# A change to a kernel

A Trainium2 kernel in raw Bass. Each change is traced through the code before it is run; then its result is given, and at the end why.

## The inputs

From the reference program:

~~~python
D_MODEL = 1024
BATCH = 1
SEQ = 128
DEPTH = 1
DEC_BATCH = 1
DEC_SEQ = 256
PAST_LEN = 128
GRID_W = 64
POOL_WIDTH = 512
POOL_GROUPS = 4
POOL_GROUP_DIM = POOL_WIDTH // POOL_GROUPS
POOL_WINDOWS = (2, 4, 8, 16)
MLSTM_HEADS = 4
MLSTM_HEAD_DIM = 128
MLSTM_WIDTH = MLSTM_HEADS * MLSTM_HEAD_DIM
MIX_WIDTH = POOL_WIDTH + MLSTM_WIDTH
N_DIR = 2
GATE_COLS = N_DIR * 2 * MLSTM_HEADS
IN_COLS = POOL_WIDTH + 4 * MLSTM_WIDTH + GATE_COLS
CHUNK = 64
N_EXPERTS = 64
TOP_K = 6
N_EXPERT_GROUPS = 8
TOPK_GROUPS = 4
EXPERT_DIM = 256
SHARED_DIM = 256
ROUTED_SCALE = 2.5
N_MOD = 6
EPS = 1e-6
kernel_name = "hybrid_pool_mlstm_moe_flow_step"
_drawn_inputs = setup_inputs
def setup_inputs(seed: int = 0) -> dict:
    key = jax.random.key(seed)
    ks = jax.random.split(key, 26)
    D = D_MODEL
    H, Dh = MLSTM_HEADS, MLSTM_HEAD_DIM
    def nrm(k, shape, s):
        return jax.random.normal(k, shape, jnp.float32) * s
    def gain(k):
        return 1.0 + nrm(k, (DEPTH, D), 0.05)
    b_i = nrm(ks[0], (DEPTH, N_DIR, 1, H), 0.1)
    b_f = 3.0 + 3.0 * jax.random.uniform(ks[1], (DEPTH, N_DIR, 1, H), jnp.float32)
    return {
        "x_prompt": nrm(ks[2], (BATCH, SEQ, D), 1.0),
        "x_sample": nrm(ks[3], (DEC_BATCH, DEC_SEQ, D), 1.0),
        "state_C": nrm(ks[4], (DEC_BATCH, DEPTH, N_DIR, H, Dh, Dh), 0.3),
        "state_n": nrm(ks[5], (DEC_BATCH, DEPTH, N_DIR, H, Dh), 0.3),
        "state_m": nrm(ks[6], (DEC_BATCH, DEPTH, N_DIR, H), 1.0),
        "c": nrm(ks[7], (DEC_BATCH, D), 1.0),
        "c_ctx": nrm(ks[8], (D,), 1.0),
        "w_ada": nrm(ks[9], (DEPTH, D, N_MOD * D), 0.5 * D ** -0.5),
        "b_ada": nrm(ks[10], (DEPTH, N_MOD * D), 0.1),
        "g_pre_mix": gain(ks[11]),
        "w_in": nrm(ks[12], (DEPTH, D, IN_COLS), D ** -0.5),
        "b_gate": jnp.concatenate([b_i, b_f], axis=2),
        "w_pool": nrm(ks[13], (DEPTH, POOL_GROUPS, POOL_GROUP_DIM, POOL_GROUP_DIM), POOL_GROUP_DIM ** -0.5),
        "pool_scale": 1.0 + nrm(ks[14], (DEPTH, POOL_WIDTH), 0.1),
        "w_out": nrm(ks[15], (DEPTH, MIX_WIDTH, D), MIX_WIDTH ** -0.5),
        "g_post_mix": gain(ks[16]),
        "g_pre_ffn": gain(ks[17]),
        "w_router": nrm(ks[18], (DEPTH, D, N_EXPERTS), D ** -0.5),
        "b_router": nrm(ks[19], (DEPTH, N_EXPERTS), 0.01),
        "w_expert_gu": nrm(ks[20], (DEPTH, N_EXPERTS, D, 2 * EXPERT_DIM), D ** -0.5),
        "w_expert_down": nrm(ks[21], (DEPTH, N_EXPERTS, EXPERT_DIM, D), EXPERT_DIM ** -0.5),
        "w_shared_gu": nrm(ks[22], (DEPTH, D, 2 * SHARED_DIM), D ** -0.5),
        "w_shared_down": nrm(ks[23], (DEPTH, SHARED_DIM, D), SHARED_DIM ** -0.5),
        "g_post_ffn": gain(ks[24]),
    }
def setup_inputs(seed=0):
    import zlib
    import numpy as np
    out = dict(_drawn_inputs(seed))
    spreads = {}
    factors = {'g_post_ffn': 4.048}
    for name, (base, spread) in spreads.items():
        noise = np.random.default_rng([zlib.crc32(name.encode()), seed]).standard_normal(out[name].shape)
        drawn = base * np.exp(spread * noise) if base else spread * noise
        out[name] = __import__('jax').numpy.asarray(drawn.astype(out[name].dtype))
    for name, factor in factors.items():
        out[name] = (out[name] * factor).astype(out[name].dtype)
    return out
~~~

## The kernel

This version passes the check below. Parts that the changes do not touch are left out, as marked.

~~~python
from contextlib import ExitStack
import numpy as np
import concourse.bass as bass
from concourse import mybir
P = 128
D = 1024
NC = D // P
T_CTX, T_LAT = 128, 256
T = T_CTX + T_LAT
NT = T // P
GRID_W = 64
WINDOWS = (2, 4, 8, 16)
H = 4
DH = 128
DV = DH + 1
MW = H * DH
NE = 64
NG = 8
TOPK = 6
TOPG = 4
F = 256
CAP = 64
EPS = 1e-6
ROUTED_SCALE = 2.5
NEG = -1e30
# ... lines 26 to 35 stand in the diff
ROUNDS = -(-(T - BLOCK) // CAP)
N_OVER = (T * TOPK) // (BLOCK + 1) + 1
N_OVER += -N_OVER % 4
N_TAB = NE + N_OVER + 2
# ... lines 40 to 45 left out
def plan():
# ... lines 47 to 63 left out
    for g in groups:
        first, made = 0, []
# ... lines 66 to 69 left out
        assert first == 4
        out.append(made)
    return out
# ... lines 73 to 83 stand in the diff
ALU = mybir.AluOpType
ACT = mybir.ActivationFunctionType
# ... lines 86 to 90 left out
C_IOTA = C_MASK + 2 * P
# ... lines 92 to 123 left out
class Chain:
    def __init__(self, engine, semaphore, count=0):
        self.engine, self.semaphore, self.count = engine, semaphore, count
# ... lines 127 to 129 left out
    def wait(self):
        self.engine.wait_ge(self.semaphore, self.count)
# ... lines 132 to 134 left out
def build_layer(nc, t_in, t_out):
    with ExitStack() as ctx:
        cursor = [(nc.sbuf_base + 31) // 32 * 32]
        def at(name, shape, offset, dt=F32):
            return nc.alloc_sbuf_tensor_at(name, shape, dt, offset=offset)
# ... lines 140 to 145 left out
        def region(nbytes):
            o = cursor[0]
            cursor[0] += nbytes
            return o
# ... lines 150 to 161 stand in the diff
        hT = place("hT", [P, NC, T])
        w_hi = [at(f"w_hi{k}", [P, NC // 2, MW], tail[k], F32R) for k in range(2)]
# ... lines 164 to 166 left out
        onehotT = [at(f"onehotT{b}", [P, NT, P], cursor[0] + 1536 * b, F32R) for b in range(2)]
        sil = at("sil", [P, F], cursor[0] + 3072)
# ... lines 169 to 180 stand in the diff
        table_e = at("table_e", [1, N_TAB + 2], cursor[0], I32)
        sil_s = at("sil_s", [P, F], cursor[0])
# ... lines 183 to 188 stand in the diff
        ones = const[:, C_ONES:C_ONES + P]
        iota = const[:, C_IOTA:C_IOTA + P]
# ... lines 191 to 206 left out
        e_t = [at("e0", [P, 4, P], BC + 15104), at("e1", [P, 4, P], BC + 17152)]
        p_t = [at("p0", [P, 4, P], BC + 19200), at("p1", [P, 4, P], BC + 21248)]
        dT = [at("dT0", [P, T], BC + 15104), at("dT1", [P, T], BC + 17152)]
# ... lines 210 to 222 stand in the diff
        u_tok = at("u_tok", [P, NT, MW], Z)
        hsum = at("hsum", [P, NT, MW], Z)
# ... lines 225 to 236 left out
        sel = at("sel", [P, 2, 32], BC + 23296)
        ada_acc = {4: at("ada_acc4", [P, 2, 512], Z), 5: at("ada_acc5", [P, 2, 512], Z + 4096),
                   6: at("ada_acc6", [P, 2, 512], BC + 10240), 7: at("ada_acc7", [P, 2, 512], Z),
# ... lines 240 to 274 stand in the diff
        rden = small[:, 9:12]
        wsum = small[:, 12:15]
# ... lines 277 to 283 left out
        psum = ctx.enter_context(nc.psum_tensor("psum", [P, 8 * 512], F32))
        def bank(b, a=0, z=512):
            return psum[:, 512 * b + a:512 * b + z]
# ... lines 287 to 289 left out
        gu_in = [sem(f"gu_in{s}") for s in range(SLOTS)]
        dn_in = [sem(f"dn_in{s}") for s in range(SLOTS)]
        gu_used = [sem(f"gu_used{s}") for s in range(SLOTS)]
        dn_used = [sem(f"dn_used{s}") for s in range(SLOTS)]
        out_sem, m_out = sem("out_sem"), sem("m_out")
        dve_own, act_own = sem("dve_own"), sem("act_own")
# ... lines 296 to 316 left out
        wo_done, msq, tn_ready, x1_ready, xsq, hp_ready, hi_ready, lo_ready = (
            sem("wo_done"), sem("msq"), sem("tn_ready"), sem("x1_ready"), sem("xsq"), sem("hp_ready"),
            sem("hi_ready"), sem("lo_ready"))
        h2T_done, h2T_ready = sem("h2T_done"), sem("h2T_ready")
        logit_done, prob_ready, emask_ready, pos_done, item_ready, tab_done, tab_ready = (
            sem("logit_done"), sem("prob_ready"), sem("emask_ready"), sem("pos_done"), sem("item_ready"),
            sem("tab_done"), sem("tab_ready"))
        beaten_ready, rank_done, order_item_ready, order_done, order_ready = (
            sem("beaten_ready"), sem("rank_done"), sem("order_item_ready"), sem("order_done"), sem("order_ready"))
# ... lines 326 to 329 left out
        oh_ready, slots_done, wsl_ready = sem("oh_ready"), sem("slots_done"), sem("wsl_ready")
        hgT_done, hgT_ready, ident_ready = sem("hgT_done"), sem("hgT_ready"), sem("ident_ready")
        iota_ready, x_saved, x_back = sem("iota_ready"), sem("x_saved"), sem("x_back")
        ohT_ready, yhi_ready, y_ready = sem("ohT_ready"), sem("yhi_ready"), sem("y_ready")
        grow2_ready, gate_out, gate_rows_in, total_done, fsq, y_out = (
            sem("grow2_ready"), sem("gate_out"), sem("gate_rows_in"), sem("total_done"),
            sem("fsq"), sem("y_out"))
        mod_dram = nc.dram_tensor("mod_rows", [2, 12, 512], F32).ap()
        x_dram = nc.dram_tensor("x_mid", [P, NT, D], F32).ap()
        def rows_to_dram(engine, m, first, end, semaphore):
            engine.dma_start(mod_dram[m, first:end, :].rearrange("i (j x) -> j i x", j=4), modrow[m:m + 97:32, first:end, :])\
                .then_inc(semaphore, 16)
        def row_from_dram(engine, dst, m, first, semaphore):
# ... lines 343 to 349 left out
        w_egu = t_in["w_expert_gu"][0].rearrange("e (p c) n -> e p c n", c=NC)
        w_edn = t_in["w_expert_down"][0].rearrange("e (p j) n -> e p j n", j=2)
        COL = {"u": 0, "q": MW, "k": 2 * MW, "v": 3 * MW, "o": 4 * MW}
# ... lines 353 to 360 stand in the diff
                return w_ada[:, :, 512 * i:512 * (i + 1)]
            if name[0] == "w":
                i = int(name[1:])
                return w_out[:, :, 512 * i:512 * (i + 1)]
            if name == "s":
# ... lines 366 to 379 stand in the diff
            else:
                engine.wait_ge(z_done, n + 1 - sum(m < n for m in ends))
# ... lines 382 to 387 left out
        SPLIT = [(w, half) for w in ("q", "k", "v", "o", "u", "w0", "w1") for half in range(2)]
        PARTS = ((0, 2), (2, 4), (4, 8))
        def half_free(engine, k):
            if k >= 2:
                w, half = SPLIT[k - 2]
                if half == 0:
                    engine.wait_ge(half_used, k // 2)
                else:
# ... lines 396 to 402 stand in the diff
                .then_inc(w_lo_ready, 1)
# ... lines 404 to 409 left out
        def natural(d, tile):
            if d == 0:
                return slice(P * tile, P * tile + P)
            first = T_CTX - 1 if tile == 0 else T - 1 - P * (tile - 1)
# ... lines 414 to 417 left out
        def products(t, n):
# ... lines 419 to 432 left out
            for qs in range(NT):
                mine = [b for b in range(4) if bl[b][1] == qs]
                for b in mine:
                    ins = t.matmul(bank(6, DV * qs, DV * (qs + 1)), pt[:, b, :], v1[:, bl[b][0], h, :],
# ... lines 437 to 451 stand in the diff
        block = ctx.enter_context(nc.Block())
        @block.sync
        def _(sp):
            for i in range(NT):
                src = t_in["x_prompt"][0] if i == 0 else t_in["x_sample"][0, P * (i - 1):P * i, :]
                sp.dma_start(x[:, i, :], src).then_inc(x_in, 16)
# ... lines 458 to 466 stand in the diff
                    continue
                sp.dma_start(w_gu[s][:, :, :], chunk_source(name)).then_inc(gu_in[s], 16)
# ... lines 469 to 507 stand in the diff
                over_pair(0, 0)
# ... lines 509 to 520 left out
            for i in range(NT):
                sp.wait_ge(y_out, i + 1)
                dst = t_out[0][0] if i == 0 else t_out[1][0, P * (i - 1):P * i, :]
                sp.dma_start(dst, x[:, i, :]).then_inc(out_sem, 16)
            sp.wait_ge(out_sem, 16 * (NT + 2))
            sp.wait_ge(m_out, 32)
        @block.scalar
        def _(a):
            own = Chain(a, act_own)
            a.wait_ge(zeroed, 1)
            for m, name in enumerate(("c_ctx", "c")):
                src = (t_in["c_ctx"] if m == 0 else t_in["c"][0]).rearrange("(p c) -> p c", c=NC)
                a.dma_start(ct[:, m, :], src).then_inc(ct_in, 16)
# ... lines 534 to 540 left out
            a.activation(sum_sq, sum_sq, ACT.Sqrt, bias=eps, scale=1.0 / D).then_inc(sq_ready, 1)
            def high(k):
                w, half = SPLIT[k]
                i = chunk[w]
# ... lines 545 to 553 stand in the diff
                for m, (lo, hi) in enumerate(((0, T_CTX), (T_CTX, T))):
# ... lines 555 to 581 left out
            def z_evac(n):
                w, i = z_units[n]
                wait_unit(a, n)
                if w == "q":
                    a.activation(qT[:, i, :], bank(z_bank(n), 0, T), ACT.Copy).then_inc(z_act, 1)
                elif w == "k":
                    a.activation(kT[:, i, :], bank(z_bank(n), 0, T), ACT.Copy, scale=DH ** -0.5).then_inc(z_act, 1)
# ... lines 589 to 651 left out
            def exponentials(n):
# ... lines 653 to 661 left out
                for b, (ks, qs) in enumerate(blocks(d)):
                    src = em[d][:, qs, :] if ks == qs else bank(4 + d, P * qs, P * qs + P)
# ... lines 664 to 697 left out
            def sh_silu(i):
# ... lines 699 to 704 left out
                a.activation(sil_s[:, :], bank(SH_BANK[i], 0, F), ACT.Silu).then_inc(silu_ready, 1)
# ... lines 706 to 708 left out
            a.dma_start(t_out[2][0, 0].rearrange("d h k v -> k (d h) v"), c0n[:, :, 0:DH]).then_inc(out_sem, 16)
            with nc.allow_non_contiguous_dma(reason="a few hundred single values"):
                a.dma_start(t_out[3][0, 0].rearrange("d h k -> k (d h)"),
                            c0n[:, :, DH:DV].rearrange("p r o -> p (r o)")).then_inc(out_sem, 16)
# ... lines 713 to 732 left out
            for i in range(NT):
                if i:
# ... lines 735 to 751 stand in the diff
            a.wait_ge(gate_out, 32)
            for k in range(GROUPS):
                s_last, loads = load_wait(first_load[k + 1] - 1)
# ... lines 755 to 759 left out
                y_high(s_last, loads)
                for b, c in chunks[4:]:
# ... lines 762 to 771 stand in the diff
                y_high(2 * q + 1, loads)
            a.wait_ge(tab_ready, 1)
            n_pairs = a.value_load(table_e[0:1, N_TAB:N_TAB + 1], min_val=0, max_val=OVER_PAIRS)
# ... lines 775 to 796 left out
        def _(v):
# ... lines 798 to 840 left out
            def low_tokens(n):
                first, end = PARTS[n]
# ... lines 843 to 851 left out
            low_tokens(1)
# ... lines 853 to 862 stand in the diff
                        v.wait_ge(h1_act, NC)
# ... lines 864 to 871 left out
                for c in range(c_first, c_end):
                    for m in range(2):
                        part = bank((4 if i == 4 else 6) + m)
# ... lines 875 to 882 left out
                        ins.then_inc(*((gu_used[s], 1) if (c, m) == (NC - 1, 1) else (ada_part, 1)))
# ... lines 884 to 948 left out
            def outputs(n):
# ... lines 950 to 962 left out
                for i in range(NT):
                    dst = hsum[:, i, DH * h:DH * (h + 1)]
# ... lines 965 to 1100 left out
            def f_first(i):
                for n in range(2):
# ... lines 1103 to 1109 stand in the diff
            v.wait_ge(mod_ready, 12)
            v.tensor_tensor(modrow[:, 10:12, :], modrow[:, 10:12, :], grow[:, 0, :, :], ALU.mult).then_inc(grow2_ready, 1)
            own.link(v.tensor_tensor(comb[:, :, :], s_prob[:, :, :], emask[:, :, :], ALU.mult))
# ... lines 1113 to 1127 left out
            v.tensor_scalar(beaten[:, :], key[0:NE, :], items[0:NE, 0:1], None, ALU.is_lt).then_inc(beaten_ready, 1)
            def slots_of(e, weights, rows, column, first, width, after=None):
                own.add(v.tensor_copy(weights[:, :, 2 + 2 * column:4 + 2 * column],
                                      comb2[:, :, bass.ds(e, 1), :].rearrange("p i o w -> p i (o w)")))
                for i in range(NT):
                    dst = rows[:, i, first:first + width]
# ... lines 1134 to 1206 left out
            def over_items():
# ... lines 1208 to 1224 left out
                v.tensor_scalar(diag_r[:, :], ident[:, 0:N_OVER + 2], items[:, 1:2], None, ALU.mult).then_inc(item_ready, 1)
# ... lines 1226 to 1235 left out
            def f_add(p):
                for c in range(6):
# ... lines 1238 to 1240 left out
                    dst = f_acc[:, i, 512 * n:512 * (n + 1)]
                    v.tensor_tensor(dst, dst, bank(5 + n), ALU.add).then_inc(f_added, 1)
# ... lines 1243 to 1247 left out
            def over_count():
# ... lines 1249 to 1255 left out
                v.tensor_copy(table_e[0:1, N_TAB:N_TAB + 1], items[0:1, 2:3]).then_inc(tab_ready, 1)
                v.wait_ge(tab_ready, 1)
            for k in range(GROUPS):
                b, j = BATCH_OF[k]
                nxt = found_after(k - 1) if k else None
# ... lines 1261 to 1267 stand in the diff
                    f_add(k - 1)
                onehot_T(k % 2, k % RING)
# ... lines 1270 to 1272 left out
                elif k == 1:
                    for m in range(BATCH):
                        make_onehot(2, m)
# ... lines 1276 to 1284 stand in the diff
                p = jj * 2 + (GROUPS + q)
                own.count = jj * (2 * STEPS) + (count0 + q * STEPS)
                make_onehot_over(jj, q)
# ... lines 1288 to 1323 left out
        def _(g):
# ... lines 1325 to 1331 left out
            g.wait_ge(gu_in[3], 16)
# ... lines 1333 to 1346 left out
            for m in range(2):
                for k, first in enumerate((4, 8, 6)):
                    row_from_dram(g, bc[:, 3 * m + k, :], m, first, bc_in[m])
# ... lines 1350 to 1367 stand in the diff
                row_from_dram(g, gate_rows[m][:, :], m, 10, gate_rows_in)
        @block.tensor
# ... lines 1370 to 1379 stand in the diff
                    t.wait_ge(z_act, min(i - 1, 4))
                for c in range(NC):
# ... lines 1382 to 1385 left out
                ins.then_inc(gu_used[s], 1)
# ... lines 1387 to 1411 left out
                               ident.rearrange("p (j r) -> p j r", j=4)[:, :, 0:2], start=True, stop=True)
# ... lines 1413 to 1419 stand in the diff
                        t.wait_ge(tl_ready, 1 if half == 0 else len(PARTS))
                    for n in units:
                        i = z_units[n][1]
                        prior = before(n)
                        if half == 0 and prior is not None:
                            if prior in by_act:
                                t.wait_ge(z_act, by_act.index(prior) + 1)
                            else:
                                t.wait_ge(z_dve, by_dve.index(prior) + 1)
# ... lines 1429 to 1440 left out
                        if half:
                            ins.then_inc(gu_used[s] if n in ends else z_done, 1)
# ... lines 1443 to 1527 left out
            for n in range(2 * H):
                if n + 2 < 2 * H:
                    minus_maxima(n + 2)
                products(t, n)
# ... lines 1532 to 1538 stand in the diff
                    ins = three(t, bank(2 * i + n), (tT_hi[half][:, j, cols], tT_lo[:, c, cols]),
                                (w_hi[half][:, j, :], w_lo[s][:, c, :]), c == 0, c == NC - 1)
                if half == 0 and i == NT - 1:
                    ins.then_inc(half_used, 1)
                elif half == 1 and i == NT - 1:
                    ins.then_inc(gu_used[s], 1)
                elif half == 1 and n == 1:
                    ins.then_inc(wo_done, 1)
            t.wait_ge(w_lo_ready, SPLIT.index(("w0", 0)) + 1)
# ... lines 1548 to 1566 left out
            for step in range(3 * NT):
                (n, half), i = rest[step // NT], step % NT
                if step < NT:
                    t.wait_ge(mT_ready, i + 1)
# ... lines 1571 to 1577 stand in the diff
                    ins = t.transpose(bank(2 * i, P * c, P * c + P), hp[:, c::NC], ident)
                    if c % 4 == 3:
                        ins.then_inc(h2T_done, 1)
            def sh_gu(i, between=None):
                t.wait_ge(gu_in[s_sh], 16 * PRE)
# ... lines 1583 to 1589 left out
                ins.then_inc(sh_gu_done if i < NT - 1 else gu_used[s_sh], 1)
# ... lines 1591 to 1595 left out
            EVERY = [(i, part) for i in range(NT) for part in (h_hi, h_lo)]
            def gather(b, c, products=range(2 * NT)):
                width = P * len(BATCHES[b])
                if products[0] == 0 and NC * b + c >= 2:
                    t.wait_ge(hgT_ready, NC * b + c - 1)
                for n in products:
                    i, part = EVERY[n]
# ... lines 1603 to 1606 left out
            def sh_down(i):
                t.wait_ge(actT_ready, i + 1)
                t.wait_ge(dn_in[s_sh], 16)
# ... lines 1610 to 1648 left out
            t.wait_ge(hi_ready, NT)
            t.wait_ge(lo_ready, NT)
# ... lines 1651 to 1659 left out
            t.matmul(bank(4, NE, 2 * NE), ones[0:NE, :], diag_s[:, :], start=True, stop=True).then_inc(order_done, 1)
# ... lines 1661 to 1676 left out
            def tiles_of(group_slots, width):
                made = []
                for s, first, end in group_slots:
                    for col in range(first, end, width):
                        made.append((s, slice(col, col + width), col + width == end))
                return made
            def over_rows():
# ... lines 1684 to 1702 stand in the diff
                            ins = t.matmul(bank(3 + n)[rows, :], actT[:, j, rows], w_dn[s][:, j, 512 * n:512 * (n + 1)],
                                           start=(j == 0), stop=(j == 1), tile_position=(0, rows.start))
                            if n == 1 and j == 1 and last:
                                ins.then_inc(dn_used[s], 1)
# ... lines 1707 to 1713 left out
            for k in range(GROUPS):
                uses = [load_wait(first_load[k] + m) for m in range(len(PLAN[k]))]
                tiles = tiles_of([(s, BLOCK * f, BLOCK * (f + n)) for (s, _), (_, f, n) in zip(uses, PLAN[k])],
# ... lines 1717 to 1723 stand in the diff
                    t.wait_ge(oh_ready, b + 2)
# ... lines 1725 to 1738 left out
                    next(outputs, None)
                down(k, tiles, uses)
                for m, c in chunks[4:]:
# ... lines 1742 to 1752 stand in the diff
                slots(onehot_over, token_w[:, 0, 0, :, :], 0, 2)
                t.wait_ge(hgT_ready, p * 2 + (NC * NB - 2 * GROUPS))
# ... lines 1755 to 1762 left out
                t.wait_ge(ohT_ready, p)
# ... lines 1764 to 1770 stand in the diff
                i, n = divmod(c, 2)
# ... lines 1772 to 1788 left out
            t.wait_ge(tab_ready, 1)
            n_pairs = t.value_load(table_e[0:1, N_TAB:N_TAB + 1], min_val=0, max_val=OVER_PAIRS)
            with t.If(n_pairs < 1):
                t.wait_ge(f_added, 6 * GROUPS)
                first_totals()
                t.wait_ge(ohT_ready, GROUPS)
                t.wait_ge(y_ready, GROUPS)
# ... lines 1796 to 1821 left out
def kernel(**inputs):
# ... lines 1823 to 1830 left out
    for key, a in arrays.items():
        t_in[key[3:]] = nc.dram_tensor(key, a.shape, mybir.dt.from_np(a.dtype), kind="ExternalInput").ap()
    t_out = [nc.dram_tensor(f"out_{i}", shape, F32, kind="ExternalOutput").ap() for i, shape in enumerate(_OUTS)]
# ... lines 1834 to 1836 left out
~~~

## The check

Each version is built for the chip and then run in the instruction-level simulator with its race detector on. The run must end, and the outputs must be finite and agree with the reference within bounds. A version can fail by a data race, a semaphore race, a deadlock, NaN or inf, wrong values, a read of memory that it has not written, or a refusal by the build. The simulator fills memory that was never written with NaN and refuses most reads of bytes that still belong to an earlier tile.

## Change 1, to the kernel above

~~~diff
--- before.py
+++ after.py
@@ -26,10 +26,11 @@
 BIG = 1e30
 FAR = 4096.0
 BLOCK = 32
-SLOTS = 4
+SLOTS = 5
+PSLOTS = 4
 RING = 8
 BATCH = 4
-FIXED = 4
+FIXED = 6
 TRIPLES = 6
 SINGLES = 22
 FIRST_SINGLE = NE - SINGLES
@@ -73,11 +74,11 @@
 PLAN = plan()
 GROUPS = len(PLAN)
 LOADS = [r for g in PLAN for r, _, _ in g]
-BATCHES = [list(range(0, FIXED // 2))] + [list(range(k, min(k + BATCH, GROUPS))) for k in range(FIXED // 2, GROUPS, BATCH)]
+BATCHES = [[0, 1]] + [list(range(k, min(k + BATCH, GROUPS))) for k in range(2, GROUPS, BATCH)]
 NB = len(BATCHES)
 BATCH_OF = [(b, j) for b, groups in enumerate(BATCHES) for j in range(len(groups))]
 ENDS = [groups[-1] + 1 for groups in BATCHES]
-assert GROUPS % 2 == 0 and FIXED == 4 and sorted(LOADS) == list(range(NE)) and LOADS[:FIXED] == list(range(FIXED))
+assert GROUPS % 2 == 0 and SLOTS <= FIXED and sorted(LOADS) == list(range(NE)) and LOADS[:FIXED] == list(range(FIXED))
 F32 = mybir.dt.float32
 F32R = mybir.dt.float32r
 I32 = mybir.dt.int32
@@ -150,12 +151,18 @@
         def sem(name):
             return ctx.enter_context(nc.semaphore(name))
         w_gu, w_dn, w_lo, tail = [], [], [], []
-        for s in range(SLOTS):
+        for s in range(PSLOTS):
             w_lo.append(at(f"w_lo{s}", [P, NC, 2 * F], cursor[0], F32R))
             w_gu.append(place(f"w_gu{s}", [P, NC, 2 * F]))
             tail.append(cursor[0])
             w_dn.append(place(f"w_dn{s}", [P, 2, D]))
         onehot = [at(f"onehot{b}", [P, NT, BATCH * P], cursor[0] + 6144 * b, F32R) for b in range(2)]
+        flags = at("flags", [P, ROUNDS, NE], cursor[0])
+        index = at("index", [P, ROUNDS, NE], cursor[0] + 1536)
+        match = at("match", [P, ROUNDS, NE], cursor[0] + 3072)
+        match2 = at("match2", [P, ROUNDS, NE], cursor[0] + 4608)
+        diag_e = at("diag_e", [P, N_OVER + 2], cursor[0])
+        diag_r = at("diag_r", [P, N_OVER + 2], cursor[0] + 512)
         x = place("x", [P, NT, D])
         tT_lo = at("tT_lo", [P, NC, T], cursor[0], F32R)
         hT_at = cursor[0]
@@ -169,12 +176,16 @@
         act = at("act", [P, 2, P], cursor[0] + 4096)
         actT = at("actT", [P, 2, P], cursor[0] + 5120)
         modrow = place("modrow", [P, 12, P])
-        token_w = at("token_w", [P, 2, BATCH, NT, 8], cursor[0] + 1024, F32R)
+        token_w = at("token_w", [P, 2, BATCH, NT, 8], cursor[0], F32R)
+        iota3 = at("iota3", [P, NT, P], cursor[0] + 1024)
+        part = at("part", [P, NE], cursor[0] + 2560)
+        alloc = at("alloc", [P, NE], cursor[0] + 2816)
         grow = place("grow", [P, 3, 2, P])
         comb2 = at("comb2", [P, NT, NE, 2], cursor[0], F32R)
         wsl = at("wsl", [P, RING], cursor[0] + 1536)
         idx = at("idx", [P, RING], cursor[0] + 1568)
         rank0 = at("rank0", [P, N_OVER + 2], cursor[0] + 1600)
+        items = at("items", [P, 8], cursor[0] + 1920)
         w_router = place("w_router", [P, NC, NE])
         b_router = place("b_router", [P, NE])
         small = place("small", [P, 48])
@@ -183,6 +194,8 @@
         scT = place("scT", [P, NC, 32])
         BC = region(24576)
         Z = region(49152)
+        w_gu.append(at("w_gu4", [P, NC, 2 * F], Z + 24576))
+        w_dn.append(at("w_dn4", [P, 2, D], Z + 40960))
         assert cursor[0] <= nc.sbuf_usable_end, (cursor[0], nc.sbuf_usable_end)
         ident = const[:, C_IDENT:C_IDENT + P]
         tri = const[:, C_TRI:C_TRI + P]
@@ -210,13 +223,13 @@
         w_pool = at("w_pool", [P, len(WINDOWS), P], BC + 21248)
         g_nat = at("g_nat", [36, 3, T], BC + 15104)
         bc = at("bc", [P, 6, D], BC)
-        hgT = [at("hgT0", [P, NC, BATCH * P], BC), at("hgT1", [P, NC, BATCH * P], Z + 32768)]
+        hgT = at("hgT", [P, NC * BATCH, P], BC)
+        hgT_over = at("hgT_over", [P, NC, P], BC)
         act_s = at("act_s", [P, 2, P], BC + 16384)
         actT_s = at("actT_s", [P, 2, P], BC + 17408)
         y_hi = at("y_hi", [P, D], BC + 16384, F32R)
         y_lo = at("y_lo", [P, D], BC + 20480, F32R)
-        comb = at("comb", [P, NT, NE], Z + 24576)
-        iota3 = at("iota3", [P, NT, P], Z + 24576)
+        comb = at("comb", [P, NT, NE], BC + 21760)
         onehot_over = at("onehot_over", [P, NT, P], Z + 40960, F32R)
         last_sq = at("last_sq", [P, D], BC)
         last_t = at("last_t", [P, D], BC + 4096)
@@ -240,35 +253,26 @@
                    8: at("ada_acc8", [P, 2, 512], BC + 6144), 9: at("ada_acc9", [P, 2, 512], BC + 10240)}
         h_hi = at("h_hi", [P, NT, NC, P], Z, F32R)
         h_lo = at("h_lo", [P, NT, NC, P], Z + 12288, F32R)
-        gate_rows = [at("gate_ctx", [P, D], Z + 32768), at("gate_lat", [P, D], Z + 36864)]
+        gate_rows = [at("gate_ctx", [P, D], BC + 8192), at("gate_lat", [P, D], BC + 12288)]
         junk = at("junk", [P, D], Z + 36864)
         tn = at("tn", [P, D], Z + 24576)
         hp = at("hp", [P, D], Z + 28672)
         f_acc = at("f_acc", [P, NT, D], hT_at)
-        R = Z + 32768
+        R = BC
         s_prob = at("s_prob", [P, NT, NE], R)
         biased = at("biased", [P, NT, NE], R + 768)
         ext = at("ext", [P, NT, NE + 2], R + 1536)
         chosen = at("chosen", [P, NT, NE + 2], R + 2336)
         emask = at("emask", [P, NT, NE], R + 3136)
-        top2 = at("top2", [P, NT * NG, 8], Z + 24576)
-        gext = at("gext", [P, NT, NG + 4], Z + 25344)
-        gout = at("gout", [P, NT, NG + 4], Z + 25536)
-        best = at("best", [P, NT, 8], Z + 25728)
-        flags = at("flags", [P, ROUNDS, NE], Z + 26112)
-        index = at("index", [P, ROUNDS, NE], Z + 27648)
-        match = at("match", [P, ROUNDS, NE], Z + 29184)
-        match2 = at("match2", [P, ROUNDS, NE], Z + 30720)
-        items = at("items", [P, 8], Z + 32256)
-        alloc = at("alloc", [P, NE], Z + 32288)
-        key = at("key", [P, NE], Z + 27648)
-        own_key = at("own_key", [NE, NE], Z + 27904)
-        beaten = at("beaten", [NE, NE], Z + 28160)
-        ranked = at("ranked", [NE, NE], Z + 28416)
-        diag_s = at("diag_s", [NE, NE], Z + 28672)
-        part = at("part", [P, NE], Z + 28928)
-        diag_e = at("diag_e", [P, N_OVER + 2], Z + 26112)
-        diag_r = at("diag_r", [P, N_OVER + 2], Z + 26624)
+        top2 = at("top2", [P, NT * NG, 8], BC + 20480)
+        gext = at("gext", [P, NT, NG + 4], BC + 21248)
+        gout = at("gout", [P, NT, NG + 4], BC + 21440)
+        best = at("best", [P, NT, 8], BC + 21632)
+        key = at("key", [P, NE], BC + 22528)
+        own_key = at("own_key", [NE, NE], BC + 22784)
+        beaten = at("beaten", [NE, NE], BC + 23040)
+        ranked = at("ranked", [NE, NE], BC + 23296)
+        diag_s = at("diag_s", [NE, NE], BC + 23552)
         sum_sq = small[:, 0:3]
         rstd = small[:, 3:6]
         den = small[:, 6:9]
@@ -353,8 +357,14 @@
         order = ["a0", "a1", "a2", "a3", "q", "a4", "a5", "k", "v", "a6", "a7", "o", "u", "a8", "a9",
                  "w0", "w1", "a10", "a11", "s"]
         chunk = {name: i for i, name in enumerate(order)}
-        PRE = len(order) // SLOTS
-        assert len(order) % SLOTS == 0 and chunk["s"] % SLOTS == SLOTS - 1
+        PRE = len(order) // PSLOTS
+        assert len(order) % PSLOTS == 0 and chunk["s"] % PSLOTS == PSLOTS - 1
+        def pre(s):
+            return PRE if s < PSLOTS else 0
+        def loads_of(s):
+            return len(range(s, NE, SLOTS))
+        OVER_LOADS = PRE + loads_of(0)
+        assert all(pre(s) + loads_of(s) == OVER_LOADS for s in range(4))
         def chunk_source(name):
             if name[0] == "a" and name != "a":
                 i = int(name[1:])
@@ -366,14 +376,14 @@
                 return w_sgu
             return w_in[:, :, COL[name]:COL[name] + MW]
         def dn_base(s):
-            return 1 if s == SLOTS - 1 else 0
+            return 1 if s == PSLOTS - 1 else 0
         z_units = ([("q", i) for i in range(H)] + [("k", i) for i in range(H)] + [("v", i) for i in range(NT)]
                    + [("o", i) for i in range(NT)] + [("u", i) for i in range(NT)])
         by_act = [n for n, (w, _) in enumerate(z_units) if w in "qko"]
         by_dve = [n for n, (w, _) in enumerate(z_units) if w in "vu"]
         ends = {n: w for n, (w, _) in enumerate(z_units) if n + 1 == len(z_units) or z_units[n + 1][0] != w}
         def wait_chunk(engine, name):
-            engine.wait_ge(gu_used[chunk[name] % SLOTS], chunk[name] // SLOTS + 1)
+            engine.wait_ge(gu_used[chunk[name] % PSLOTS], chunk[name] // PSLOTS + 1)
         def wait_unit(engine, n):
             if n in ends:
                 wait_chunk(engine, ends[n])
@@ -396,7 +406,7 @@
                     wait_chunk(engine, w)
         def low(engine, k):
             w, half = SPLIT[k]
-            s = chunk[w] % SLOTS
+            s = chunk[w] % PSLOTS
             cs = slice(4 * half, 4 * half + 4)
             engine.wait_ge(w_hi_ready, k + 1)
             engine.tensor_tensor(w_lo[s][:, cs, :], w_gu[s][:, cs, :], w_hi[half][:, :, :].bitcast(F32), ALU.subtract)\
@@ -437,15 +447,30 @@
                                    start=(b == mine[0]), stop=(b == mine[-1]))
             ins.then_inc(pv_done, 1)
         def load_wait(n):
-            return n % SLOTS, PRE + 1 + n // SLOTS
+            return n % SLOTS, pre(n % SLOTS) + 1 + n // SLOTS
         first_load = [sum(len(g) for g in PLAN[:k]) for k in range(GROUPS + 1)]
         def refills(k):
             return [n + SLOTS for n in range(first_load[k], first_load[k + 1]) if n + SLOTS < NE]
+        OVER_STEP = BATCHES[NB - 2][0]
+        assert NB % 2 == 0 and len(BATCHES[NB - 1]) <= 2
         def chunks_of(k):
             b, j = BATCH_OF[k]
             if b == NB - 1 or (b == 0 and j == 0):
                 return []
             return [(b + 1, c) for c in (range(NC) if b == 0 else (2 * j, 2 * j + 1))]
+        unit = [{(c, j): 2 * c + j for c in range(NC) for j in range(2)},
+                {(c, j): BATCH * c + j for c in range(NC) for j in range(BATCH)}]
+        for b in range(1, NB - 1):
+            unit.append({(2 * j + u, g): unit[b][4 * u + g, j] for j in range(BATCH) for u in range(2)
+                         for g in range(len(BATCHES[b + 1]))})
+        bits = hgT[:, :, :].rearrange("p (a b c d e) q -> p a b c d e q", a=2, b=2, c=2, d=2, e=2)
+        def columns_of(b, c):
+            first = unit[b][c, 0]
+            steps = [unit[b][c, g] - first for g in ((1, 2) if len(BATCHES[b]) == BATCH else (1,))]
+            assert all(unit[b][c, g] == first + sum(d for n, d in enumerate(steps) if g >> n & 1)
+                       for g in range(len(BATCHES[b])))
+            at_bit = [slice(None) if 1 << (4 - n) in steps else first >> (4 - n) & 1 for n in range(5)]
+            return bits[:, at_bit[0], at_bit[1], at_bit[2], at_bit[3], at_bit[4], :], steps == sorted(steps)
         def found_after(k):
             b, j = BATCH_OF[k]
             return b + 1 if j == 1 and b + 1 < NB else None
@@ -458,9 +483,9 @@
             a7, o = chunk["a7"], chunk["o"]
             for name in order[:a7] + ["o", "a7"] + order[o + 1:]:
                 i = chunk[name]
-                s = i % SLOTS
-                if i >= SLOTS:
-                    sp.wait_ge(gu_used[s], i // SLOTS)
+                s = i % PSLOTS
+                if i >= PSLOTS:
+                    sp.wait_ge(gu_used[s], i // PSLOTS)
                 if name == "q":
                     sp.dma_start(w_gu[s][:, 0:NC // 2, :], chunk_source(name)[:, 0:NC // 2, :]).then_inc(q_in, 16)
                     sp.dma_start(w_gu[s][:, NC // 2:NC, :], chunk_source(name)[:, NC // 2:NC, :]).then_inc(gu_in[s], 16)
@@ -469,39 +494,47 @@
                 if name == "s":
                     wait_chunk(sp, "w1")
                     sp.dma_start(w_dn[s][:, :, :], w_sdn).then_inc(dn_in[s], 16)
-            for e in range(SLOTS):
-                sp.wait_ge(gu_used[e], PRE)
+            for e in (0, 1, 2, 4, 3):
+                if e < PSLOTS:
+                    sp.wait_ge(gu_used[e], PRE)
+                else:
+                    sp.wait_ge(out_sem, 32)
+                    sp.wait_ge(xsq, NT)
+                    sp.wait_ge(h2T_done, 2 * NT)
+                    sp.wait_ge(hi_ready, NT)
+                    sp.wait_ge(lo_ready, NT)
                 sp.dma_start(w_gu[e][:, :, :], w_egu[e]).then_inc(gu_in[e], 16)
                 if dn_base(e):
                     sp.wait_ge(dn_used[e], dn_base(e))
                 sp.dma_start(w_dn[e][:, :, :], w_edn[e]).then_inc(dn_in[e], 16)
             sp.wait_ge(order_ready, 1)
             for k in range(GROUPS):
-                chosen_e = {n: sp.value_load(table_e[0:1, LOADS[n]:LOADS[n] + 1], min_val=0, max_val=NE - 1)
+                chosen_e = {n: LOADS[n] if LOADS[n] < FIXED else
+                            sp.value_load(table_e[0:1, LOADS[n]:LOADS[n] + 1], min_val=0, max_val=NE - 1)
                             for n in refills(k)}
                 for n, e in chosen_e.items():
                     s = n % SLOTS
-                    sp.wait_ge(gu_used[s], PRE + n // SLOTS)
-                    sp.dma_start(w_gu[s][:, :, :], w_egu[bass.ds(e, 1)].rearrange("e p c n -> p (e c) n"))\
+                    sp.wait_ge(gu_used[s], pre(s) + n // SLOTS)
+                    sp.dma_start(w_gu[s][:, :, :], (w_egu[e:e + 1] if LOADS[n] < FIXED else w_egu[bass.ds(e, 1)]).rearrange("e p c n -> p (e c) n"))\
                         .then_inc(gu_in[s], 16)
                 for n, e in chosen_e.items():
                     s = n % SLOTS
                     sp.wait_ge(dn_used[s], n // SLOTS + dn_base(s))
-                    sp.dma_start(w_dn[s][:, :, :], w_edn[bass.ds(e, 1)].rearrange("e p j n -> p (e j) n"))\
+                    sp.dma_start(w_dn[s][:, :, :], (w_edn[e:e + 1] if LOADS[n] < FIXED else w_edn[bass.ds(e, 1)]).rearrange("e p j n -> p (e j) n"))\
                         .then_inc(dn_in[s], 16)
             sp.wait_ge(hgT_done, NC * NB)
             sp.wait_ge(slots_done, GROUPS)
+            sp.wait_ge(tab_ready, 1)
             sp.dma_start(x[:, :, :], x_dram).then_inc(x_back, 16)
-            sp.wait_ge(tab_ready, 1)
             n_pairs = sp.value_load(table_e[0:1, N_TAB:N_TAB + 1], min_val=0, max_val=OVER_PAIRS)
             def over_pair(jj, q):
                 for half in range(2):
                     s = 2 * q + half
                     e = sp.value_load(table_e[0:1, bass.ds(jj * 4 + (NE + s), 1)], min_val=0, max_val=NE - 1)
-                    sp.wait_ge(gu_used[s], jj + (PRE + NE // SLOTS))
+                    sp.wait_ge(gu_used[s], jj + OVER_LOADS)
                     sp.dma_start(w_gu[s][:, :, :], w_egu[bass.ds(e, 1)].rearrange("e p c n -> p (e c) n"))\
                         .then_inc(gu_in[s], 16)
-                    sp.wait_ge(dn_used[s], jj + (NE // SLOTS + dn_base(s)))
+                    sp.wait_ge(dn_used[s], jj + (OVER_LOADS - PRE + dn_base(s)))
                     sp.dma_start(w_dn[s][:, :, :], w_edn[bass.ds(e, 1)].rearrange("e p j n -> p (e j) n"))\
                         .then_inc(dn_in[s], 16)
             with sp.If(n_pairs > 0):
@@ -545,9 +578,9 @@
                 if k == 0:
                     a.wait_ge(q_in, 16)
                 else:
-                    a.wait_ge(gu_in[i % SLOTS], 16 * (i // SLOTS + 1))
+                    a.wait_ge(gu_in[i % PSLOTS], 16 * (i // PSLOTS + 1))
                 half_free(a, k)
-                a.activation(w_hi[half][:, :, :], w_gu[i % SLOTS][:, 4 * half:4 * half + 4, :], ACT.Copy)\
+                a.activation(w_hi[half][:, :, :], w_gu[i % PSLOTS][:, 4 * half:4 * half + 4, :], ACT.Copy)\
                     .then_inc(w_hi_ready, 1)
             high(0)
             def shifted(c):
@@ -735,17 +768,21 @@
                     sh_silu(i)
                 actT_evac(i + 1, actT_s)
             def hgT_evac(b, c):
-                if (b, c) == (1, 0):
-                    a.wait_ge(out_sem, 32)
                 width = P * len(BATCHES[b])
+                dst, high_first = columns_of(b, c)
+                src = bank(c % 2, 0, width)
+                if width == BATCH * P:
+                    src = src.rearrange("p (h l q) -> p h l q" if high_first else "p (h l q) -> p l h q", h=2, l=2)
+                else:
+                    src = src.rearrange("p (g q) -> p g q", q=P)
                 a.wait_ge(hgT_done, NC * b + c + 1)
-                a.activation(hgT[b % 2][:, c, 0:width], bank(c % 2, 0, width), ACT.Copy).then_inc(hgT_ready, 1)
+                a.activation(dst, src, ACT.Copy).then_inc(hgT_ready, 1)
             def gate(p, s_last, loads):
                 a.wait_ge(gu_used[s_last], loads)
                 a.wait_ge(a_ready, p + NT)
                 a.activation(sil[:, :], bank(2, 0, F), ACT.Silu).then_inc(silu_ready, 1)
             def y_high(s_last, loads):
-                a.wait_ge(dn_used[s_last], loads + (dn_base(s_last) - PRE))
+                a.wait_ge(dn_used[s_last], loads + (dn_base(s_last) - pre(s_last)))
                 a.activation(y_hi[:, :], bank(3, 0, 1024), ACT.Copy).then_inc(yhi_ready, 1)
             for c in range(NC):
                 hgT_evac(0, c)
@@ -762,10 +799,10 @@
                     hgT_evac(b, c)
             def over(jj, q):
                 p = jj * 2 + (GROUPS + q)
-                loads = jj + (PRE + 1 + NE // SLOTS)
+                loads = jj + (OVER_LOADS + 1)
                 for n in range(2):
                     a.wait_ge(hgT_done, p * 2 + (NC * NB - 2 * GROUPS + n + 1))
-                    a.activation(hgT[0][:, 4 * n:4 * n + 4, 0:P], bank(n).rearrange("p (c s) -> p c s", c=4), ACT.Copy)\
+                    a.activation(hgT_over[:, 4 * n:4 * n + 4, :], bank(n).rearrange("p (c s) -> p c s", c=4), ACT.Copy)\
                         .then_inc(hgT_ready, 1)
                 gate(p, 2 * q + 1, loads)
                 actT_evac(p + (NT + 1), actT)
@@ -853,10 +890,10 @@
             low_tokens(2)
             def ada_sums(i, c_first=0, c_end=NC):
                 n = chunk[f"a{i}"]
-                s = n % SLOTS
+                s = n % PSLOTS
                 done = 15 * sorted(ada_acc).index(i)
                 if c_first == 0:
-                    v.wait_ge(gu_in[s], 16 * (n // SLOTS + 1))
+                    v.wait_ge(gu_in[s], 16 * (n // PSLOTS + 1))
                     if i >= 6:
                         wait_chunk(v, f"a{i - 1}")
                     if i == 4:
@@ -1103,7 +1140,7 @@
                     if (i, n) != (NT - 1, 1):
                         v.wait_ge(f_done, 2 * i + n + 1)
                     else:
-                        v.wait_ge(dn_used[SLOTS - 1], 1)
+                        v.wait_ge(dn_used[PSLOTS - 1], 1)
                     v.tensor_copy(f_acc[:, i, 512 * n:512 * (n + 1)], bank(5 + n)).then_inc(f_added, 1)
             sh_a(1)
             v.wait_ge(grow2_in, 32)
@@ -1261,7 +1298,7 @@
                 if nxt is not None:
                     for m, g in enumerate(BATCHES[nxt]):
                         tokens_of(ENDS[nxt], m, g % RING, parts_of(g))
-                if k == 5:
+                if k == OVER_STEP + 2:
                     over_table()
                 group_act(k, k % RING)
                 if k:
@@ -1276,9 +1313,9 @@
                 elif b + 2 < NB and j < len(BATCHES[b + 2]):
                     make_onehot(b + 2, j)
                 low_y(k)
-                if k == 3:
+                if k == OVER_STEP:
                     over_items()
-                if k == 5:
+                if k == OVER_STEP + 2:
                     over_count()
             count0 = own.count
             def over(jj, q):
@@ -1350,18 +1387,17 @@
             low(g, 12)
             low(g, 13)
             g.wait_ge(mods_final, 2)
+            g.wait_ge(x1_ready, NT)
+            g.dma_start(x_dram, x[:, :, :]).then_inc(x_saved, 16)
+            g.wait_ge(grow2_ready, 1)
             for i in range(NT):
                 g.tensor_scalar(token_w[:, :, :, i, 0:2].rearrange("p b j w -> p (b j) w"),
                                 const[:, C_INDEX:C_INDEX + 1].unsqueeze(1).broadcast_to([P, 2 * BATCH, 2]),
                                 float(P * i), None, ALU.add).then_inc(ident_ready, 1)
-            g.wait_ge(x1_ready, NT)
-            g.dma_start(x_dram, x[:, :, :]).then_inc(x_saved, 16)
-            g.wait_ge(grow2_ready, 1)
+            for i in range(NT):
+                g.tensor_scalar(iota3[:, i, :], iota, float(P * i), None, ALU.add).then_inc(iota_ready, 1)
             for m in range(2):
                 rows_to_dram(g, m, 10, 12, gate_out)
-            g.wait_ge(beaten_ready, 1)
-            for i in range(NT):
-                g.tensor_scalar(iota3[:, i, :], iota, float(P * i), None, ALU.add).then_inc(iota_ready, 1)
             g.wait_ge(a_ready, NT + GROUPS)
             g.wait_ge(gate_out, 32)
             for m in range(2):
@@ -1370,10 +1406,10 @@
         def _(t):
             def ada(i):
                 n = chunk[f"a{i}"]
-                s = n % SLOTS
+                s = n % PSLOTS
                 if i == 0:
                     t.wait_ge(sc_ready, 1)
-                t.wait_ge(gu_in[s], 16 * (n // SLOTS + 1))
+                t.wait_ge(gu_in[s], 16 * (n // PSLOTS + 1))
                 b = 6 + i % 2
                 if i >= 4:
                     t.wait_ge(mod_ready, max(i - 1, 4))
@@ -1413,7 +1449,7 @@
             ins.then_inc(modT_done, 1)
             def z_chunk(w):
                 units = [n for n, (name, _) in enumerate(z_units) if name == w]
-                s = chunk[w] % SLOTS
+                s = chunk[w] % PSLOTS
                 for half in range(2):
                     t.wait_ge(w_lo_ready, SPLIT.index((w, half)) + 1)
                     if w == "q":
@@ -1532,7 +1568,7 @@
                 if n % 2 and n // 2 + 2 < H:
                     scores(n // 2 + 2)
             def wo_step(n, half, i):
-                s = chunk[f"w{n}"] % SLOTS
+                s = chunk[f"w{n}"] % PSLOTS
                 for j in range(4):
                     c = 4 * half + j
                     cols = slice(P * i, P * (i + 1))
@@ -1571,7 +1607,7 @@
                 if i == 0:
                     t.wait_ge(w_lo_ready, SPLIT.index((f"w{n}", half)) + 1)
                 wo_step(n, half, i)
-            s_sh = SLOTS - 1
+            s_sh = PSLOTS - 1
             def tokens_T(i):
                 t.wait_ge(hp_ready, i + 1)
                 for c in range(NC):
@@ -1684,19 +1720,19 @@
                 t.wait_ge(item_ready, 1)
                 t.matmul(bank(7, 256, 256 + N_OVER + 2), ones, diag_e[:, :], start=True, stop=True)
                 t.matmul(bank(7, 384, 384 + N_OVER + 2), ones, diag_r[:, :], start=True, stop=True).then_inc(tab_done, 1)
-            def gate_up(tiles, columns, uses):
+            def gate_up(tiles, column, uses):
                 for s, loads in uses:
                     t.wait_ge(gu_in[s], loads * 16)
                 for c in range(NC):
                     for s, rows, last in tiles:
-                        ins = t.matmul(bank(2)[rows, :], columns[:, c, rows], w_gu[s][:, c, :],
+                        ins = t.matmul(bank(2)[rows, :], column(c)[:, rows], w_gu[s][:, c, :],
                                        start=(c == 0), stop=(c == NC - 1), tile_position=(0, rows.start))
                         if c == NC - 1 and last:
                             ins.then_inc(gu_used[s], 1)
             def down(p, tiles, uses):
                 t.wait_ge(actT_ready, p + (NT + 1))
                 for s, loads in uses:
-                    t.wait_ge(dn_in[s], (loads + (dn_base(s) - PRE)) * 16)
+                    t.wait_ge(dn_in[s], (loads + (dn_base(s) - pre(s))) * 16)
                 for n in range(2):
                     for j in range(2):
                         for s, rows, last in tiles:
@@ -1717,7 +1753,7 @@
                                  2 * BLOCK if all(n == 2 for _, _, n in PLAN[k]) else BLOCK)
                 b, j = BATCH_OF[k]
                 t.wait_ge(hgT_ready, NC * (b + 1))
-                gate_up(tiles, hgT[b % 2][:, :, P * j:P * j + P], uses)
+                gate_up(tiles, lambda c: hgT[:, unit[b][c, j], :], uses)
                 chunks = chunks_of(k)
                 outputs = combines(k)
                 if chunks:
@@ -1742,11 +1778,11 @@
                     gather(m, c)
                 if found_after(k) is not None:
                     batch_slots(found_after(k))
-                if k == 4:
+                if k == OVER_STEP + 1:
                     over_rows()
             def over(jj, q):
                 p = jj * 2 + (GROUPS + q)
-                loads = jj + (PRE + 1 + NE // SLOTS)
+                loads = jj + (OVER_LOADS + 1)
                 uses = [(2 * q, loads), (2 * q + 1, loads)]
                 tiles = tiles_of([(2 * q, 0, CAP), (2 * q + 1, CAP, P)], CAP)
                 t.wait_ge(oh_ready, p + (NB + 1 - GROUPS))
@@ -1764,7 +1800,7 @@
                 for c in range(6):
                     combine(jj * 2 + (GROUPS + q - 1), c, (q + 1) % 2)
                 t.wait_ge(hgT_ready, p * 2 + (NC * NB - 2 * GROUPS + 2))
-                gate_up(tiles, hgT[0][:, :, 0:P], uses)
+                gate_up(tiles, lambda c: hgT_over[:, c, :], uses)
                 transposes(p + (NT + 1), act)
                 down(p, tiles, uses)
             def total_so_far(c):
~~~

### Trace

1. Hunks in order.
- Constants: `SLOTS` 4 to 5, `PSLOTS = 4`, `FIXED` 4 to 6; `BATCHES` is written out and the assert relaxed.
- Arena: `flags`, `index`, `match`, `match2`, `diag_e`, `diag_r` move under `x`; `token_w`, `iota3`, `part`, `alloc` under `grow`; `items` under `w_router`; slot 4 takes Z+24576 and Z+40960.
- `hgT` becomes one 16 KiB buffer at BC. `hgT_over`, `comb`, `gate_rows`, the router scratch (`R = BC`) and the sort scratch go to BC.
- Counts: `pre`, `loads_of`, `OVER_LOADS`, `load_wait`; `PSLOTS` in the early phases.
- `unit`, `columns_of`, `OVER_STEP` are new.
- SP: load order 0, 1, 2, 4, 3 with waits, static refills below `FIXED`, and `tab_ready` before `x_back`.
- ACT: `hgT_evac` gets a permuted view and loses its `out_sem` wait.
- DVE and PE: overflow work moves to `OVER_STEP`.
- GpSimd: `token_w` and `iota3` now follow `grow2_ready`.
- PE: `gate_up` takes a column function.

2. Constants. `ROUNDS` = ceil(352/64) = 6; `N_OVER` = 69+1 = 70, raised to 72. The body of `plan` is left out. Six triples of 3 blocks, 36 doubles and 22 singles give 18+72+22 = 112 blocks, or 28 groups, which fits its assert of four blocks per group. Batches are then [0,1], six of four, and [26,27]: `NB` = 8, last length 2, `OVER_STEP` = 22. The new asserts hold.

3. Load counts. `PRE` = 20/4 = 5. `loads_of` is 13, 13, 13, 13, 12, so slots 0 to 3 total 18 and the assert holds. Load 4: slot 4, `pre` 0, `gu_in[4]` ≥ 16, matching its first DMA. Refill 9 waits `gu_used[4]` ≥ 1 and `dn_used[4]` ≥ 1. Refill 8 in slot 3 waits `gu_used` ≥ 6 and `dn_used` ≥ 1+1. Overflow at jj=0 waits `gu_used` ≥ 18 and `dn_used` ≥ 13 (14 for slot 3). All meet. Can refills starve a group? A group uses at most four loads, so its last load a+3 replaces a-2, which belongs to an earlier group. No cycle appears.

4. Slot 4's bytes are Z+24576 to Z+49152. Former tenants include `tn`, `hp`, `junk` and whatever the state outputs read. SP waits `out_sem` 32, `xsq`, `h2T_done` 6, `hi_ready` and `lo_ready`. Can another DMA supply that 32? The y stores come later on SP itself, so only the two state stores can. `onehot_over` shares Z+40960, but it is made after `low_y(27)`, behind the last `down`; closed by `yhi_ready`, whose producer waits `dn_used`.

5. Under `x`: each of the four [6,64] tiles is 1536 bytes, filling 0 to 6144, exactly `onehot[0]`. Batch 6 is the last even batch; its gathers happen during groups 18 to 21 and its slot products at 19. DVE writes `flags` after `low_y(22)`, behind `gate_up(22)`, which waits `hgT_ready` 56. Batch 7 uses `onehot[1]`. The restore of `x` could overwrite live tables, but SP now waits `tab_ready` first, after PE and DVE have used them.

6. Under `grow` (3072 bytes): `token_w` 0–768, `iota3` 1024–2560, `part` to 2816, `alloc` to 3072. The last printed reader of `grow[:, 0]` increments `grow2_ready`, and GpSimd waits for it before both writes. The dropped `beaten_ready` wait guarded the old Z+24576 alias with `comb`, which has gone. `items` ends at 1952 of `w_router`'s 2048; `rank0` ends at 1896.

7. BC. `top2` 20480–21248, `gext` to 21392, `gout` to 21584, `best` to 21728, `comb` 21760–22528, sort tiles to 23808: disjoint. They replace `bc`, whose readers precede `hi_ready` and `lo_ready`. `s_prob` lies under `hgT`; its product into `comb` stands on DVE before the onehots are built, and evacuation follows a gather. `gate_rows` at BC+8192 to 16384 sit under `hgT` also; GpSimd waits `a_ready` ≥ 31, after group 27's `gate_up`. `last_t` ends at BC+8192, and `hgT_over` at BC+4096.

8. Single `hgT`: can batch b+1 overwrite columns still to be read? Batch 1 is gathered at k=1, after `gate_up(1)`, the last batch-0 reader. For b ≥ 1, step j writes chunks 2j and 2j+1 into `unit[b][4u+g, j]`, the eight units group j has just finished. TensorE matmuls complete in program order, as the Trainium skill's TensorE page states, and ACT waits `hgT_done`; ordered.

9. The view. Batch 1: 4c+j, steps [1,2]. Batch 2: 16u+4g+j, steps [4,8]. Batch 3: 16(g&1)+4j+2u+(g>>1), steps [16,1], unsorted, so the source is "p l h q" and the destination runs bit 16 (l) then bit 1 (h); it matches. Batch 4 has [2,4], batch 5 [8,16], batch 6 [1,2]; batch 7 is 16u+4g+j with one step 4 and a three-dimensional source. Every assert holds, and `gate_up` reads the same units.

10. Overflow timing. Before, `over_rows` ran at k=4, one step after a `batch_slots` at k=3, and behind `down(4)`, hence behind DVE's `tokens_of`. Now `over_rows` runs at k=23, directly after `batch_slots(7)`, while DVE's `tokens_of` comes at k=24. `over_rows` itself waits only `item_ready`, and writes `bank(7, 256, ...)` and `bank(7, 384, ...)`. Does DVE read slot results in bank 7 at that time? The Trainium skill's PSUM page says two engines on one bank and quadrant at once raise a collision. The bank that `slots` writes and the waits of `tokens_of` are in lines left out, so this stays open; no printed line proves a conflict.

11. Fixed experts 4 and 5 fall in group 2, batch 1, so the omitted `parts_of` must cover them; SP's own refill 5 uses a static index, `w_egu[5:6]`, with the same rearranged shape as the dynamic form.

12. Weighing. Space, counts, permutation and the moved tiles come out consistent. The riskiest new access is the `hgT` reuse, closed by `a.wait_ge(hgT_done, NC * b + c + 1)` behind `gate_up`. The remaining doubt is the bank-7 overlap at k=23, a possible data race resting on unseen lines. A pass is the more likely forecast.

Verdict before the run: it passes the check (chance of passing: 60 in 100).

### Result

The version failed with a data race.

~~~text
PsumBankConflict: PSUM bank conflict (core 0): DVE READ(psum) and the earlier PE WRITE(psum) both use PSUM bank 7, partitions 0-31, and nothing orders them: the earlier instruction is PE instruction #2712 and engine DVE is only synchronized with PE instructions through #2710.
Prior Instruction I-10157 :  PE Matmult out=[dt.float32@psum_set+3968:[[4096, 128], [1, 74]]] in=[dt.float32@diag_r_68_set:[[74, 128], [1, 74]], dt.float32@const_77_set+256:[[840, 128], [1, 128]]] start_tensor_calc=True stop_tensor_calc=True tile_size=(128, 128) tile_position=(0, 0)  update:S[tab_done]++1
Current Instruction I-6016 : DVE TensorCopy wait:S[slots_done]>=28 out=[dt.float32@idx_91_set+2:[[8, 128], [1, 1]]] in=[dt.float32@psum_set+3584:[[4096, 128], [1, 1]]]  update:S[dve_own]++1
Prior Instruction Traceback:
  File 
~~~

## Trying a fix

Step 10 found it: the PE write at 3968, bank 7 column 384, is the `diag_r` product of `over_rows` at k=23; the DVE read at 3584, after `slots_done` 28, is batch 7's. `OVER_STEP` is one group early; all four uses must shift, preventing a cycle through `tab_done`.

~~~diff
--- before.py
+++ after.py
@@ -452,5 +452,5 @@
         def refills(k):
             return [n + SLOTS for n in range(first_load[k], first_load[k + 1]) if n + SLOTS < NE]
-        OVER_STEP = BATCHES[NB - 2][0]
+        OVER_STEP = BATCHES[NB - 2][0] + 1
         assert NB % 2 == 0 and len(BATCHES[NB - 1]) <= 2
         def chunks_of(k):
~~~

With 23, `over_items` runs at k=23, `over_rows` after `down(24)`, and `over_table` at k=25, the spacing of the passing version. `down(24)` waits `actT_ready`, which likely follows DVE's k=24 reads. The scratch under `onehot[0]` is freed no later, and 25 is below 28 groups. A second fault in the `hgT` view, the moved scratch or a left-out count may still show, but a pass is more likely. Chance of passing: 72 in 100.

The patched version passed the check.

The run confirms that the patch cures the fault: `over_rows` again stands behind the `down` that follows the reads; it was not run on a chip. "all four uses must shift" claims too much: on the printed lines `over_items` could stay at k=22, since it precedes both the PE writes and `over_table` either way (not run). `over_table` does have to move with `over_rows`: at k=24 it would come before `group_act(24)`, for which `down(24)` likely waits. The patch makes the overflow tables one group later. That `actT_ready` follows the k=24 reads rests on left-out lines.

## Why change 1 failed

The deciding rule is in the Trainium skill's PSUM page: two engines on one bank × quadrant at once raise `PSUM_COLLISION`, disjoint columns included, and colliding reads return wrong data. Before the change, `down(4)` stood between `batch_slots` and `over_rows`, and its wait for `actT_ready` likely held the writes behind the read. On hardware the fault would show whenever the accesses overlap (not run).

The trace in hindsight. Step 10 had the right place and the right order, and noted that one `down` had dropped out between the two calls. It then called the clash unproved, and step 12, which named the `hgT` reuse as the riskiest access instead, weighed it as a pass.

The bank could be narrowed from printed lines. During the groups, `hgT_evac` reads the output of `gather` from banks 0 and 1, `gate_up` writes bank 2, `down` banks 3 and 4, and `f_add` reads `bank(5 + n)`. That points to bank 7, and `over_rows` starting at column 256 suggests a bank shared with something below it. The lost `down` deserved more weight: it was the only printed barrier between the reader of the slot results and `over_rows`.

The trace named no second fault, and the patched version showed none. The spacing of the passing kernel was the simplest guide: slots at k=3, `over_rows` at 4, `over_table` at 5. The change kept the distances among the overflow calls but lost their distance to the `batch_slots` before them.

To carry over. When a change moves PE work that writes a shared PSUM bank to another loop step, find what now orders it against each access to that bank and quadrant by another engine. A semaphore raised by an earlier matmul lets the reader start, but does not hold later PE writes to that bank, in any column, behind the read.
